# A change to a kernel

A Trainium2 kernel in Tile for eight cores. Each change is traced through the code before it is run; then its result is given, and at the end why.

## The inputs

From the reference program:

~~~python
D_MODEL = 1024
BATCH = 1
SEQ = 512
DEPTH = 2
N_META = 16
EXPAND = 2
D_INNER = EXPAND * D_MODEL
N_A = DEPTH // 2
N_B = DEPTH - N_A
GLA_HEADS = 4
GLA_DK_TOTAL = D_INNER // 2
GLA_HEAD_K = GLA_DK_TOTAL // GLA_HEADS
GLA_HEAD_V = D_INNER // GLA_HEADS
GLA_GATE_RANK = 16
GLA_GATE_NORMALIZER = 16.0
GLA_CHUNK = 16
GLA_IN_COLS = 2 * GLA_DK_TOTAL + D_INNER + GLA_GATE_RANK + D_INNER
FOX_HEADS = 16
FOX_HEAD_DIM = D_INNER // FOX_HEADS
FOX_BLOCK = 128
FOX_IN_COLS = 2 * D_INNER
KV_COLS = 2 * D_INNER + FOX_HEADS
RMS_EPS = 1e-6
NEG_INF = -1e30
kernel_name = "gla_fox_yoco_meta_hybrid"
_drawn_inputs = setup_float32
def setup_float32(seed: int = 0) -> dict:
    key = jax.random.key(0)
    ks = jax.random.split(key, 16)
    f32 = jnp.float32
    nrm = lambda k, shape, scale: jax.random.normal(k, shape, f32) * scale
    return {
        "x": nrm(ks[0], (BATCH, SEQ, D_MODEL), 1.0),
        "meta_tokens": nrm(ks[1], (N_META, D_MODEL), 1.0),
        "norm_g": 1.0 + nrm(ks[2], (DEPTH, D_MODEL), 0.02),
        "gla_w_in": nrm(ks[3], (N_A, D_MODEL, GLA_IN_COLS), D_MODEL ** -0.5),
        "gla_w_gate_up": nrm(ks[4], (N_A, GLA_GATE_RANK, GLA_DK_TOTAL), GLA_GATE_RANK ** -0.5),
        "gla_b_gate": nrm(ks[5], (N_A, GLA_DK_TOTAL), 0.02),
        "gla_head_norm_g": 1.0 + nrm(ks[6], (N_A, GLA_HEAD_V), 0.02),
        "gla_w_out": nrm(ks[7], (N_A, D_INNER, D_MODEL), 0.5 * D_INNER ** -0.5),
        "kv_norm_g": 1.0 + nrm(ks[8], (D_MODEL,), 0.02),
        "fox_w_kv": nrm(ks[9], (D_MODEL, KV_COLS), D_MODEL ** -0.5),
        "fox_b_forget": nrm(ks[10], (FOX_HEADS,), 0.02),
        "fox_w_in": nrm(ks[11], (N_B, D_MODEL, FOX_IN_COLS), D_MODEL ** -0.5),
        "fox_w_out": nrm(ks[12], (N_B, D_INNER, D_MODEL), 0.5 * D_INNER ** -0.5),
        "final_norm_g": 1.0 + nrm(ks[13], (D_MODEL,), 0.02),
    }
def setup_float32(seed=0):
    import zlib
    import numpy as np
    out = dict(_drawn_inputs(seed))
    spreads = {}
    factors = {'norm_g': 4.274,
     'gla_b_gate': 8.0,
     'gla_head_norm_g': 8.0,
     'kv_norm_g': 8.0,
     'fox_b_forget': 8.0,
     'final_norm_g': 2.746}
    for name, (base, spread) in spreads.items():
        noise = np.random.default_rng([zlib.crc32(name.encode()), seed]).standard_normal(out[name].shape)
        drawn = base * np.exp(spread * noise) if base else spread * noise
        out[name] = __import__('jax').numpy.asarray(drawn.astype(out[name].dtype))
    for name, factor in factors.items():
        out[name] = (out[name] * factor).astype(out[name].dtype)
    return out
def setup_inputs():
    return {k: jnp.asarray(v).astype(jnp.bfloat16) for k, v in setup_float32(0).items()}
~~~

## The kernel

This version passes the check below. Parts that the changes do not touch are left out, as marked.

~~~python
from contextlib import ExitStack
import numpy as np
import ml_dtypes
import concourse.bass as bass
import concourse.tile as tile
from concourse import mybir
ACT = mybir.ActivationFunctionType
ALU = mybir.AluOpType
BF = mybir.dt.bfloat16
F16 = mybir.dt.float16
F32 = mybir.dt.float32
U16 = mybir.dt.uint16
L = 528
HALF = 264
N = 88
M = 11
EPS = 1e-6
ALL8 = ("core_a", "core_b", "hbm")
HEAD4 = ("core_a", "core_b")
def input_shard_spec():
    return {
        "gla_w_gate_up": (None, None, HEAD4),
        "gla_b_gate": (None, HEAD4),
        "gla_w_out": (None, HEAD4, None),
        "fox_b_forget": (ALL8,),
        "fox_w_out": (None, ALL8, None),
    }
QI, QD, QL32, QL64 = 0, N, 2 * N, 2 * N + 32
KD, KL64, KL32 = 2 * N + 56, 3 * N + 56, 3 * N + 120
ETOT = 3 * N + 152
# ... lines 31 to 47 left out
def _pack(parts, dt):
    off, cols, o = {}, [], 0
    for k, v in parts.items():
        off[k] = (o, v.shape[1])
        o += v.shape[1]
        cols.append(v)
    return off, np.concatenate(cols, 1).astype(dt)
def _consts16():
    te, trem = _tables()
    a = np.arange(N)
    tri = (np.arange(128)[:, None] <= a[None, :]).astype(np.float64)
    return _pack({"te": te, "trem": trem, "id": np.eye(128), "tri": tri}, np.float16)
def _constsbf():
    neg = np.where(np.arange(N)[None, :] > np.arange(128)[:, None], 1e30, 0.0)
    return np.concatenate([np.eye(128), neg], 1).astype(ml_dtypes.bfloat16)
def _half_table():
    t = np.zeros((2, 128, N + 1))
    a = np.arange(N)
    t[1, a, a] = 1.0
    t[0, a[16:], a[16:]] = 1.0
    t[0, N + np.arange(16), np.arange(16)] = 1.0
    t[1, :, N] = 1.0
    return t.reshape(256, N + 1).astype(np.float16)
def _own_table():
    t = np.zeros((8, 128, 2 * M))
    m = np.arange(M)
    for c in range(8):
        t[c, c * M + m, m] = 1.0
        t[c, N + m, M + m] = 1.0
    return t.reshape(1024, 2 * M).astype(ml_dtypes.bfloat16)
def _sel_table():
    t = np.zeros((128, 2 * N))
    p = np.arange(N)
    t[8 + p % 8, p] = 1.0
    t[p[:, None], N + p[None, :]] = p[:, None] // 8 == p[None, :] // 8
    return t.astype(ml_dtypes.bfloat16)
class Plan:
    HOP = 0.17
    def __init__(self, arrivals, resources, fill):
        self.fill = fill
        self.window = 0.25
        self.lean = {"ACT": 0.0, "DVE": 0.0, "POOL": 0.0}
        self.free = {}
        self.time = dict(arrivals)
        self.res = {k: [0.0] * n for k, n in resources.items()}
        self.chains = []
    def add(self, gen, prio, after=0.0):
        self.chains.append([list(prio), gen, after, None, next(gen), (after, None)])
    def start(self, chain):
        engs, durs, deps, acq, rel, sig = chain[4]
        low = 0.0
        base, on = chain[5] if "^" in deps else chain[2:4]
        for d in deps:
            if d == "^":
                continue
            if d.lstrip("?") not in self.time:
                return None
            if d[0] == "?":
# ... lines 106 to 115 left out
        for eng, dur in zip(engs, durs):
            t = base + (self.HOP if on not in (None, eng) else 0.03 if eng == "PE" else 0.12)
            t = max(t, self.free.get(eng, 0.0), low)
            cost = t + dur + (self.lean[eng] if len(engs) > 1 else 0.0)
            if best is None or cost < best[0]:
                best = (cost, t, eng, dur)
        return best[1:]
    def run(self):
        while self.chains:
            cand = [(self.start(c), i) for i, c in enumerate(self.chains)]
            cand = [(x, i) for x, i in cand if x is not None]
            assert cand, [c[4] for c in self.chains]
            first = min(x[0] for x, i in cand)
            (t, eng, dur), i = min(((x, i) for x, i in cand if x[0] <= first + self.window),
                                   key=lambda x: (self.chains[x[1]][0][0], x[0][0]))
            c = self.chains[i]
            engs, durs, deps, acq, rel, sig = c[4]
            if eng == "PE":
                self.fill(t - self.free.get(eng, 0.0))
            end = t + dur
            self.free[eng] = end
            for a in acq:
                self.res[a].sort()
                self.res[a].pop(0)
            for a in rel:
                a, _, lag = a.partition("@")
                self.res[a].append(end + float(lag or 0))
            for a in sig:
                a, _, lag = a.partition("@")
                self.time[a] = end + float(lag or 0)
            if "^" not in deps:
                c[5] = (c[2], c[3])
            if "^" not in deps or end >= c[2]:
                c[2], c[3] = end, eng
            if len(c[0]) > 1:
                c[0].pop(0)
            try:
                c[4] = c[1].send(eng)
            except StopIteration:
                self.chains.pop(i)
def step(eng, dur, deps="", acq="", rel="", sig=""):
    durs = dur if isinstance(dur, tuple) else (dur,)
    return eng.split("/"), durs, deps.split(), acq.split(), rel.split(), sig.split()
ORDER = [
# ... lines 160 to 309 left out
AFTER = [
# ... lines 311 to 321 left out
SLACK = (0.1, -0.1)
def pe(cols):
    return cols / 1950.0
def kernel(tc, ins, outs):
    nc = tc.nc
    out = outs[0]
    V, S, T, G = nc.vector, nc.scalar, nc.tensor, nc.gpsimd
# ... lines 329 to 335 left out
    with ExitStack() as ctx:
        P = ctx.enter_context(tc.sbuf_pool(name="persist", bufs=1))
        W = ctx.enter_context(tc.sbuf_pool(name="work", bufs=2))
        PS = ctx.enter_context(tc.psum_pool(name="ps", bufs=1))
        def bank(shape, dt=F32):
            return PS.tile(shape, dt, tag="mm", name="mm", bufs=7)
# ... lines 342 to 345 left out
        def q_sync(dst, src):
            nc.sync.dma_start(out=dst, in_=src)
        def wload(dst, src):
            nc.sync.dma_start(out=dst, in_=src.rearrange("(k p) c -> p k c", p=128))
        xt = [P.tile([N + 16, 1024], BF, name="x0"), P.tile([N, 1024], BF, name="x1"), P.tile([N, 1024], BF, name="x2")]
# ... lines 351 to 354 left out
        wk = P.tile([128, 8, 256], BF, name="wk", tag="wk")
        wq = P.tile([128, 8, 256], BF, name="wq", tag="wq")
        wv = P.tile([128, 8, 512], BF, name="wv", tag="wv")
        wr = P.tile([128, 8, 512], BF, name="wr", tag="wr")
        wg = P.tile([128, 8, 16], BF, name="wg")
        rows1 = P.tile([16, 128], BF, name="rows1")
        rows = P.tile([20, 128], BF, name="rows")
        kbf = P.tile([128, 128 + N], BF, name="kbf")
        hsel = P.tile([128, N + 1], F16, name="hsel")
        k16 = P.tile([128, c16.shape[1]], F16, name="k16")
        wup = P.tile([17, 256], BF, name="wup")
        S.dma_start(out=rows1[:], in_=ins["norm_g"][:, :].flatten().rearrange("(k p) -> k p", p=128))
        S.dma_start(out=wup[0:16, :], in_=ins["gla_w_gate_up"][0, :, :])
        S.dma_start(out=wg[:], in_=gw[0, :, 4096:4112].rearrange("(k p) c -> p k c", p=128))
        G.dma_start(out=kbf[:], in_=dbf[:, :])
        G.dma_start(out=wup[16:17, :], in_=ins["gla_b_gate"][:, :])
        q_sync(hsel[:], dhalf[bass.ds(half * 128, 128), :])
        q_sync(xt[1][:], xin[0, bass.ds(half * 264 + 72, N), :])
        wload(wk[:], gw[0, :, bass.ds(head * 256 + 1024, 256)])
# ... lines 374 to 385 left out
        w2 = dict((nm, P.tile([128, 8, 256], BF, name="w2" + nm)) for nm in "kq")
        wload(w2["k"][:], kvw[:, bass.ds(voff, 256)])
        wload(w2["q"][:], fw[0, :, bass.ds(voff, 256)])
        w2["v"] = P.tile([128, 8, 258], BF, name="w2v")
        bf_row = P.tile([1, 2], BF, name="bf_row")
        q_sync(bf_row[:], ins["fox_b_forget"][:].rearrange("(o c) -> o c", o=1))
        wo1 = P.tile([128, 4, 1024], BF, name="wo1")
# ... lines 393 to 397 left out
        osel = P.tile([128, 2 * M], BF, name="osel")
        ksel = P.tile([N, 2 * N], BF, name="ksel")
        wo2 = []
        def late_loads():
            yield step("SP", 2.4, "rs21", sig="xo@2.0 ksel@2.2")
            for j in range(2):
                xo.append(P.tile([N + M, 1024], BF, name="xo%d" % j, tag="xo%d" % j))
            xo.append(P.tile([N + M, 1024], BF, name="xo2"))
            q_sync(osel[:], down[bass.ds(cid * 128, 128), :])
            q_sync(xo[0][0:16, :], ins["meta_tokens"][:, :])
            q_sync(xo[0][16:N, :], xin[0, 0:72, :])
            q_sync(xo[0][N:N + M, :], xin[0, bass.ds(cid * M + 248, M), :])
            for j in (1, 2):
                q_sync(xo[j][0:N, :], xin[0, j * N - 16:j * N + N - 16, :])
                q_sync(xo[j][N:N + M, :], xin[0, bass.ds(cid * M + HALF + j * N - 16, M), :])
            q_sync(ksel[:], dsel[0:N, :])
            yield step("SP", 1.6, sig="w2r@2.0")
            w = w2["r"] = P.tile([128, 8, 256], BF, name="w2r")
            wload(w[:], fw[0, :, bass.ds(voff + 2048, 256)])
            yield step("SP", 1.6, "rb00 rb01 rb10 rb11 rb20 rb21", sig="wo2@2.0")
            w = P.tile([128, 2, 1024], BF, name="wo2", tag="wo2")
            wo2.append(w)
            nc.sync.dma_start(out=w[:], in_=ins["fox_w_out"][0, :, :].rearrange("(k p) c -> p k c", p=128))
        def c16v(name, n=None, m=None):
            o, w = o16[name]
            return k16[0:(n or 128), o:o + (m or w)]
        id16 = c16v("id")
        idb = kbf[:, 0:128]
        negm = kbf[:, 128:128 + N]
        ones_bf = P.tile([128, 128], BF, name="ones_bf")
        V.memset(ones_bf[:], 1.0)
        warm = P.tile([128, 256], BF, name="warm")
        V.memset(warm[:], 1.0)
        ones_row = P.tile([1, 128], BF, name="ones_row")
        V.memset(ones_row[:], 1.0)
        epsc = P.tile([128, 1], F32, name="epsc")
        V.memset(epsc[:], EPS)
        epsy = P.tile([128, 1], F32, name="epsy")
        V.memset(epsy[:], EPS / 4096.0)
        wps = PS.tile([128, 512], F32, name="wps")
        def fill(gap):
            cols = int((gap - 0.1) * 1500)
            while cols >= 128:
                c = min(cols, 256)
                T.matmul(wps[:, 0:c], ones_bf[:], warm[:, 0:c], start=True, stop=True)
                cols -= c
        fill(1.3)
        gains = P.tile([128, 36], F32, name="gains")
        gps = bank([128, 16], BF)
        T.transpose(gps[:], rows1[:], idb[0:16, 0:16])
        V.tensor_copy(gains[:, 0:16], gps[:])
        ghead = P.tile([128, 4], F32, name="ghead")
        sflag = P.tile([128, 1], F32, name="sflag")
        V.tensor_copy(sflag[:], hsel[:, N:N + 1])
        ktl = []
        gtl = []
        for b in range(3):
            t = P.tile([128, 2, 5, N], BF, name="ktd%d" % b)
            G.memset(t[:], 0.0)
            ktl.append(t)
            t = P.tile([128, N], F16, name="gtx%d" % b)
            V.memset(t[:], 1.0)
            gtl.append(t)
        KT = P.tile([128, 2, L], F16, name="KT")
        QT = P.tile([128, 2, L], F16, name="QT")
        SR = P.tile([128, 2, L], F16, name="SR")
        xv = P.tile([128, 5, 8, N], F16, name="xv", tag="wv")
        XV = [xv[:, t] for t in range(5)] + [P.tile([128, 8, N], F16, name="xv5", tag="xw0")[:]]
        V2 = [P.tile([N, 256], F16, name="V2_%d" % t) for t in range(6)]
        FL = [P.tile([N, 2, 2], F16, name="FL%d" % t) for t in range(6)]
        CB = P.tile([128, 2, L], F32, name="CB", tag="wq")
        h1 = [P.tile([128, 2 * M, 8], F16, name="h1_%d" % j) for j in range(3)]
        rs1 = [P.tile([128, 8, 64], F16, name="rs1_%d" % i) for i in range(2)]
        rs2 = [P.tile([128, 8, 64], F16, name="rs2_%d" % i) for i in range(2)]
        ra = [P.tile([128, 8, 8 * M], F16, name="ra%d" % j) for j in range(3)]
        rb = [P.tile([128, 2, 8, 8, M], F16, name="rb%d" % j) for j in range(3)]
        rc = [P.tile([128, 8, 8 * M], F16, name="rc%d" % t) for t in range(6)]
        rd = [P.tile([N, 8, 128], BF, name="rd%d" % t) for t in range(6)]
        shared = [t[:] for t in rs1 + rs2 + ra + rb + rc + rd]
        cc = ctx.enter_context(
            tc.collective(replica_groups=[list(range(8))], shared_outs=shared, sems=25))
        def send(dst, src, sem, **kw):
            n = cc.remote_dma_broadcast_einops(dst, src, remote_sem=cc.sems[sem], **kw)
            cc.wait_inc(cc.sems[sem], n, acquire=[dst])
        def evac(eng, dst, src, scale=None):
            if eng == "ACT":
                if scale is None:
                    S.copy(dst, src)
                else:
                    S.activation(dst, src, ACT.Copy, scale=scale)
            elif scale is None:
                V.tensor_copy(dst, src)
            else:
                V.tensor_scalar_mul(dst, src, scale)
        def on(e):
            return G if e == "POOL" else V
        def rstd_from(dst, src, n, inv, eps=None):
            S.activation(dst, src, ACT.Ln, bias=epsc[0:n, :] if eps is None else eps, scale=inv)
            S.activation(dst, dst, ACT.Exp, bias=0.0, scale=-0.5)
        def silu(dst, rp, shape, width, sig, gain=None):
            yield step("DVE", 0.07 + width * 1.04e-3, acq="sil", rel="ps")
            rcl = W.tile([128] + shape, F16, name="sil_r")
            V.tensor_scalar_max(rcl[:], rp, -80.0)
            w = 0.1 + width * 0.83e-3
            yield step("ACT", w)
            e = W.tile([128] + shape, F32, name="sil_e")
            S.activation(e[:], rcl[:], ACT.Exp, scale=-1.0)
            yield step("ACT", w)
            S.activation(e[:], e[:], ACT.Ln, bias=1.0)
            yield step("ACT", w)
            sg = W.tile([128] + shape, F16, name="sil_s")
            S.activation(sg[:], e[:], ACT.Exp, scale=-1.0)
            if gain is None:
                e = yield step("DVE/POOL", (0.07 + width * 0.55e-3, 0.1 + width * 2e-3), rel="sil", sig=sig)
                on(e).tensor_mul(dst, rcl[:], sg[:])
            else:
                e = yield step("DVE/POOL", (0.07 + width * 0.55e-3, 0.1 + width * 2e-3))
                on(e).tensor_mul(sg[:], rcl[:], sg[:])
                e = yield step("DVE/POOL", (0.07 + width * 1.04e-3, 0.1 + width * 2e-3), rel="sil", sig=sig)
                on(e).tensor_mul(dst, sg[:], gain)
        B = [dict() for _ in range(3)]
        def more_gains():
            yield step("PE", 0.12, "rows", acq="ps")
            gps2 = bank([128, 20], BF)
            T.transpose(gps2[:], rows[:], idb[0:20, 0:20])
            yield step("DVE", 0.18, rel="ps", sig="gains")
            V.tensor_copy(gains[:, 16:36], gps2[:])
            V.tensor_scalar_mul(ghead[:], gains[:, 32:36], 1.0 / 64.0)
        bfb = P.tile([N, 2], F32, name="bfb")
        def bias():
            yield step("PE", 0.1, "bfr", acq="ps")
            bp = bank([N, 2])
            T.matmul(bp[:], ones_row[:, 0:N], bf_row[:], start=True, stop=True)
            yield step("DVE", 0.07, rel="ps", sig="bfb")
            V.tensor_copy(bfb[:], bp[:])
        pick = [("hsel", hsel[0:N + 16, 0:N]), ("kbf", idb[0:N, 0:N])]
        def prep0(b):
            d = B[b]
            yield step("PE", pe(704), "x%d " % b + pick[b][0], acq="ps ps")
            tps = []
            for a in range(2):
                tp = bank([128, 4, N])
                tps.append(tp)
                for k in range(4):
                    c = a * 4 + k
                    T.matmul(tp[:, k, :], xt[b][:, c * 128:(c + 1) * 128], pick[b][1], start=True, stop=True)
            xw = d["xw"] = P.tile([128, 8, N], F16, name="xw%d" % b, tag="xw%d" % b)
            for a in range(2):
                e = yield step("ACT/DVE" if a else "DVE", (0.86, 0.43) if a else 0.43, "kbf" + " ^" * a, rel="ps", sig="xw%d" % b if a else "")
                g = gains[:, a * 4:a * 4 + 4]
                if e == "ACT":
                    for k in range(4):
                        S.activation(xw[:, a * 4 + k, :], tps[a][:, k, :], ACT.Copy, scale=g[:, k:k + 1])
                else:
                    V.tensor_mul(xw[:, a * 4:a * 4 + 4, :], tps[a][:], g.unsqueeze(2).broadcast_to([128, 4, N]))
        def norm0(b):
            d = B[b]
            n = N if b else N + 16
            junk = W.tile([n, 1024], BF, name="junk", tag="z")
            rs = P.tile([n, 1], F32, name="xrs%d" % b)
            rq = P.tile([n, 1], F32, name="xrq%d" % b)
            yield step("DVE", 0.6, "x%d" % b)
            xh = xt[b][:, 512:1024]
            V.tensor_tensor_reduce(out=junk[:, 512:1024], in0=xh, in1=xh, op0=ALU.mult, op1=ALU.add, scale=1.0 / 1024.0, scalar=EPS, accum_out=rq[:])
            yield step("ACT", 0.54)
            S.activation(junk[:, 0:512], xt[b][:, 0:512], ACT.Square, accum_out=rs[:])
            yield step("ACT", 0.45)
            rstd_from(rs[:], rs[:], n, 1.0 / 1024.0, rq[:])
            yield step("DVE", 0.15, pick[b][0])
            dg = P.tile([n, N], F16, name="dg%d" % b)
            V.tensor_scalar_mul(dg[:], pick[b][1], rs[:])
            yield step("PE", 0.05, acq="ps")
            bp = bank([128, N])
            T.matmul(bp[:], ones_bf[0:n, :], dg[:], start=True, stop=True)
            e = yield step("ACT/DVE", (0.13, 0.16), rel="ps", sig="rn%d" % b)
            rn = d["rn"] = P.tile([128, N], F16, name="rn%d" % b)
            evac(e, rn[:], bp[:])
            e = yield step("DVE/POOL", (0.46, 1.5), "xw%d" % b, sig="xn%d" % b)
            d["xn"] = P.tile([128, 8, N], F16, name="xn%d" % b)
            on(e).tensor_mul(d["xn"][:], d["xw"][:], rn[:].unsqueeze(1).broadcast_to([128, 8, N]))
        def prep(b):
            d = B[b]
            rows_n = N
            junk = W.tile([N + 16, 1024], BF, name="junk", tag="z")
            rs = P.tile([N, 1], F32, name="xrs%d" % b)
            rq = P.tile([N, 1], F32, name="xrq%d" % b)
            yield step("DVE", 0.6, "x%d" % b)
            xh = xt[b][:, 512:1024]
            V.tensor_tensor_reduce(out=junk[0:rows_n, 512:1024], in0=xh, in1=xh, op0=ALU.mult, op1=ALU.add, scale=1.0 / 1024.0, scalar=EPS, accum_out=rq[0:rows_n, :])
            yield step("ACT", 0.54)
            S.activation(junk[0:rows_n, 0:512], xt[b][:, 0:512], ACT.Square, accum_out=rs[0:rows_n, :])
            yield step("ACT", 0.45)
            rstd_from(rs[0:rows_n, :], rs[0:rows_n, :], rows_n, 1.0 / 1024.0, rq[0:rows_n, :])
            yield step("DVE", 0.15, "kbf")
            dg = P.tile([N, N], F16, name="dg%d" % b)
            V.tensor_scalar_mul(dg[:], idb[0:N, 0:N], rs[:])
            xn = P.tile([128, 8, N], F16, name="xn%d" % b)
            d["xn"] = xn
            yield step("PE", pe(704), acq="ps ps")
            tps = []
            for a in range(2):
                tp = bank([128, 4, N])
                tps.append(tp)
                for k in range(4):
                    c = a * 4 + k
                    T.matmul(tp[:, k, :], xt[b][:, c * 128:(c + 1) * 128], dg[0:rows_n, :], start=True, stop=True)
            for a in range(2):
                yield step("DVE", 0.43, "^" if a else "", rel="ps", sig="xn%d" % b if a else "")
                V.tensor_mul(xn[:, a * 4:a * 4 + 4, :], tps[a][:], gains[:, a * 4:a * 4 + 4].unsqueeze(2).broadcast_to([128, 4, N]))
        def gate(b):
            d = B[b]
            yield step("PE", 0.37, ("xn%d wg" if b > 1 else "xw%d wg") % b, acq="ps")
            xn = d["xn"] if b > 1 else d["xw"]
            gp = bank([16, N])
            for k in range(8):
                T.matmul(gp[:], wg[:, k, :], xn[:, k, :], start=k == 0, stop=k == 7)
            gt = gtl[b]
            if b > 1:
                e = yield step("ACT/DVE", (0.13, 0.16), rel="ps")
                evac(e, gt[0:16, :], gp[:])
            else:
                yield step("DVE", 0.16, "rn%d" % b, rel="ps")
                V.tensor_mul(gt[0:16, :], gp[:], d["rn"][0:16, :])
            yield step("PE", 0.14, "wup", acq="ps")
            lg = bank([N, 256])
            T.matmul(lg[:], gt[0:17, :], wup[:], start=True, stop=True)
            yield step("ACT", 0.27)
            ab = P.tile([N, 256], F32, name="ab%d" % b)
            S.activation(ab[:], lg[:], ACT.Abs)
            yield step("ACT", 0.33)
            S.activation(ab[:], ab[:], ACT.Exp, scale=-1.0)
            yield step("ACT", 0.33)
            S.activation(ab[:], ab[:], ACT.Ln, bias=1.0)
            yield step("DVE", 0.34, rel="ps", sig="la%d" % b)
            la = P.tile([N, 256], F16, name="la%d" % b)
            V.scalar_tensor_tensor(la[:], lg[:], 0.0, ab[:], op0=ALU.min, op1=ALU.subtract)
            d["la"] = la
        def kk(b):
            d = B[b]
            yield step("PE", pe(16 * N), ("xn%d wk" if b > 1 else "xw%d wk") % b, acq="ps")
            xn = d["xn"] if b > 1 else d["xw"]
            kp = bank([128, 2, N])
            for c in range(2):
                for k in range(8):
                    T.matmul(kp[:, c, :], wk[:, k, c * 128:(c + 1) * 128], xn[:, k, :], start=k == 0, stop=k == 7)
            e = yield step("ACT/DVE" if b > 1 else "DVE", (0.2, 0.25) if b > 1 else 0.25, "" if b > 1 else "rn%d" % b, rel="ps", sig="ks%d" % b)
            ks = P.tile([128, 2, N], F16, name="ks%d" % b)
            if b > 1:
                evac(e, ks[:], kp[:])
            else:
                V.tensor_mul(ks[:], kp[:], d["rn"][:].unsqueeze(1).broadcast_to([128, 2, N]))
            d["ks"] = ks
        def vv(b):
            d = B[b]
            yield step("PE", pe(16 * N), "xn%d wv0" % b, acq="ps")
            vp = bank([128, 4, N])
            for c in range(4):
                if c == 2:
                    yield step("PE", pe(16 * N), "wv1")
                for k in range(8):
                    T.matmul(vp[:, c, :], wv[:, k, c * 128:(c + 1) * 128], d["xn"][:, k, :], start=k == 0, stop=k == 7)
            e = yield step("ACT/DVE", (0.36, 0.44), rel="ps")
            vt = W.tile([128, 4, N], F16, name="vt", tag="u")
            evac(e, vt[:], vp[:], 1.0 / 16.0)
            yield step("PE", 0.28, "k16", acq="ps")
            vq = bank([N, 512], F16)
            for c in range(4):
                T.transpose(vq[:, c * 128:(c + 1) * 128], vt[:, c, :], id16)
            e = yield step("ACT/DVE", (0.48, 0.33), rel="ps", sig="vs%d" % b)
            vs = P.tile([N, 512], F16, name="vs%d" % b)
            evac(e, vs[:], vq[:])
            d["vs"] = vs
        def rem(b):
            d = B[b]
            yield step("PE", 0.3, "la%d ks%d k16" % (b, b), acq="ps ps ps")
            la, ks = d["la"], d["ks"]
            er = bank([N, 256])
            T.matmul(er[:], c16v("trem", N), la[:], start=True, stop=True)
            ktp = bank([N, 256], F16)
            for i in range(2):
                T.transpose(ktp[:, i * 128:(i + 1) * 128], ks[:, i, :], id16)
            dps = bank([128, 2])
            oe = o16["te"][0] + QI + N - 1
            for i in range(2):
                T.matmul(dps[:, i:i + 1], la[:, i * 128:(i + 1) * 128], k16[0:N, oe:oe + 1], start=True, stop=True)
            yield step("ACT", 0.27, acq="ers", rel="ps")
            ers = W.tile([N, 256], F32, name="ers")
            S.activation(ers[:], er[:], ACT.Exp)
            yield step("DVE", 0.34, rel="ps ers", sig="kr%d" % b)
            kr = P.tile([N, 256], F16, name="kr%d" % b)
            V.tensor_mul(kr[:], ktp[:], ers[:])
            d["kr"] = kr
            yield step("ACT", 0.05, rel="ps", sig="dec%d" % b)
            dec = P.tile([128, 2], F32, name="dec%d" % b)
            S.activation(dec[:], dps[:], ACT.Exp)
            d["dec"] = dec
        def state(b):
            d = B[b]
            yield step("PE", pe(1024), "kr%d vs%d" % (b, b) + (" ?st%d0 ?st%d1 ?dec%d" % (b - 1, b - 1, b) if b else ""), acq="ps ps")
            sps = []
            for i in range(2):
                sp = bank([128, 512])
                T.matmul(sp[:], d["kr"][:, i * 128:(i + 1) * 128], d["vs"][:], start=True, stop=True)
                sps.append(sp)
            st = P.tile([128, 2, 512], F16, name="st%d" % b)
            d["st"] = st
# ... lines 704 to 711 left out
        def handoff(i):
            yield step("POOL", 0.1, "st2%d" % i, sig="rs1%d@0.85" % i)
            send(rs1[i][:], B[2]["st"][:, i, :].rearrange("p (r f) -> p r f", f=64), i, rearrange="R p S f -> S p R f")
            s2 = P.tile([128, 1024], F16, name="s2_%d" % i, tag="xo%d" % i)[:, 0:512].rearrange("p (h s f) -> p h s f", h=4, s=2)
            ev = rs1[i][:].rearrange("p (h s) f -> p h s f", s=2)[:, :, 0, :]
            for s in range(2):
                e = yield step("ACT/DVE", (0.32, 0.14), "rs1%d" % i + " ^" * s)
                evac(e, s2[:, :, s, :], ev)
            yield step("POOL", 0.1, sig="rs2%d@0.85" % i)
            send(rs2[i][:], s2.rearrange("p h s f -> p (h s) f"), 20 + i, rearrange="R p S f -> S p R f")
        def carry(b):
            yield step("DVE", 0.13, "dec%d" % (b - 1) + (" sc1" if b == 2 else ""), sig="sc%d" % b)
            sc = P.tile([128, 2], F32, name="sc%d" % b)
            if b == 1:
                V.tensor_scalar_mul(sc[:], B[0]["dec"][:], sflag[:])
            else:
                V.tensor_mul(sc[:], B[1]["sc"][:], B[1]["dec"][:])
            B[b]["sc"] = sc
        def qq(b):
            d = B[b]
            yield step("PE", pe(16 * N), "xn%d wq" % b, acq="ps")
            qp = bank([128, 2, N])
            for c in range(2):
                for k in range(8):
                    T.matmul(qp[:, c, :], wq[:, k, c * 128:(c + 1) * 128], d["xn"][:, k, :], start=k == 0, stop=k == 7)
            e = yield step("ACT/DVE", (0.2, 0.25), rel="ps", sig="q%d" % b)
            q = P.tile([128, 2, N], F16, name="qs%d" % b)
            evac(e, q[:], qp[:])
            d["q"] = q
        def ee(b):
            d = B[b]
            yield step("PE", pe(2 * ETOT), "la%d k16" % b, acq="ps ps")
            es = P.tile([128, 2, ETOT], F32, name="es%d" % b)
            d["es"] = es
# ... lines 746 to 754 left out
        def lv(b):
            d = B[b]
            e = yield step("DVE/POOL", (0.6, 1.15), "q%d es%d ks%d" % (b, b, b), sig="lv%d" % b)
            q, ks, es, kt, E = d["q"], d["ks"], d["es"], ktl[b], on(e)
            d["ql32"] = P.tile([128, 2, 32], BF, name="ql32_%d" % b)
            d["ql64"] = P.tile([128, 2, 24], BF, name="ql64_%d" % b)
            E.tensor_mul(d["ql64"][:], q[:, :, 64:N], es[:, :, QL64:QL64 + 24])
            E.tensor_mul(d["ql32"][:], q[:, :, 32:64], es[:, :, QL32:QL32 + 32])
            E.tensor_mul(kt[:, :, 3, 0:64], ks[:, :, 0:64], es[:, :, KL64:KL64 + 64])
            E.tensor_mul(kt[:, :, 4, 0:32], ks[:, :, 0:32], es[:, :, KL32:KL32 + 32])
        def qix(b):
            d = B[b]
            e = yield step("DVE/POOL", (0.26, 0.45), "q%d es%d" % (b, b), sig="qi%d" % b)
            qi = P.tile([128, 2, N], F16, name="qi%d" % b)
            qx = P.tile([128, 2, N], F16, name="qx%d" % b)
            d["qi"], d["qx"] = qi, qx
            on(e).tensor_mul(qi[:], d["q"][:], d["es"][:, :, QI:QI + N])
            e = yield step("DVE/POOL", (0.26, 0.45), "sc%d" % b if b else "", sig="qx%d" % b)
            sc = d["sc"][:].unsqueeze(2).broadcast_to([128, 2, N]) if b else sflag[:].unsqueeze(1).broadcast_to([128, 2, N])
            on(e).tensor_mul(qx[:], qi[:], sc)
        def aa(b):
# ... lines 776 to 779 left out
            qd = P.tile([128, 2, N], BF, name="qd%d" % b)
# ... lines 781 to 798 left out
            at = P.tile([N, N], F16, name="at%d" % b)
            V.tensor_mul(at[:], ap[:], c16v("tri", N))
            d["at"] = at
        def rr(b):
            d = B[b]
            yield step("PE", pe(16 * N), "xn%d wr0 wr1 ?gains" % b, acq="ps")
            rp = bank([128, 4, N])
            for c in range(4):
                if c == 2:
                    yield step("PE", pe(16 * N))
                for k in range(8):
                    T.matmul(rp[:, c, :], wr[:, k, c * 128:(c + 1) * 128], d["xn"][:, k, :], start=k == 0, stop=k == 7)
            sr = P.tile([128, 4, N], F16, name="sr%d" % b)
            d["sr"] = sr
            yield from silu(sr[:], rp[:], [4, N], 4 * N, "sr%d" % b, ghead[:].unsqueeze(2).broadcast_to([128, 4, N]))
        def orms(b):
            d = B[b]
            yield step("ACT", 0.36, "u%d" % b, rel="ps", sig="sq%d" % b)
            sq = W.tile([128, 4, N], BF, name="sq")
            S.activation(sq[:], d["op"][:], ACT.Square, scale=1.0 / (64.0 * 512.0 ** 0.5))
            yield step("PE", pe(4 * N), acq="ps")
            ssp = bank([128, N])
            for c in range(4):
                T.matmul(ssp[:], ones_bf[:], sq[:, c, :], start=c == 0, stop=c == 3)
            yield step("ACT", 0.17)
            rs = d["rs"] = P.tile([128, N], F32, name="ors%d" % b)
            S.activation(rs[:], ssp[:], ACT.Ln, bias=epsy[:])
            yield step("ACT", 0.17, rel="ps", sig="ors%d" % b)
            S.activation(rs[:], rs[:], ACT.Exp, scale=-0.5)
        def oy(b):
            d = B[b]
            yield step("PE", pe(4 * N * (5 if b else 3)), "vs%d at%d qi%d qx%d" % (b, b, b, b) + (" st%d0 st%d1" % (b - 1, b - 1) if b else "") + " rs20 rs21 ?sr%d ?gains" % b, acq="ps", sig="op%d" % b)
            s0 = [rs2[i][:].rearrange("p r f -> p (r f)") for i in range(2)]
            op = bank([128, 4, N])
            for c in range(4):
                T.matmul(op[:, c, :], d["vs"][:, c * 128:(c + 1) * 128], d["at"][:], start=True, stop=False)
                if b:
                    for i in range(2):
                        T.matmul(op[:, c, :], B[b - 1]["st"][:, i, c * 128:(c + 1) * 128], d["qi"][:, i, :], start=False, stop=False)
                for i in range(2):
                    T.matmul(op[:, c, :], s0[i][:, c * 128:(c + 1) * 128], d["qx"][:, i, :], start=False, stop=i == 1)
            d["op"] = op
            yield step("DVE", 0.44, "sr%d gains" % b, sig="u%d" % b)
            u = W.tile([128, 4, N], F16, name="u", tag="u")
            V.tensor_mul(u[:], op[:], d["sr"][:])
            yield step("PE", pe(16 * N), "wo1", acq="ps ya")
            ys = []
            def ymm(hf):
                y = bank([128, 4, N])
                for k in range(4):
                    for c in range(4):
                        kc = (hf * 4 + k) * 128
                        T.matmul(y[:, k, :], wo1[:, c, kc:kc + 128], u[:, c, :], start=c == 0, stop=c == 3)
                ys.append(y)
            ymm(0)
            yield step("PE", pe(16 * N), acq="ps")
            ymm(1)
            ya = W.tile([128, N, 8], F16, name="ya", tag="ya", bufs=3)
            for hf in range(2):
                yield step("DVE", 0.44, "ors%d" % b + " ^" * hf, rel="ps")
                V.tensor_mul(ya[:, :, hf * 4:hf * 4 + 4], tok_major(ys[hf]), d["rs"][:].unsqueeze(2).broadcast_to([128, N, 4]))
            yield step("POOL", 0.1, rel="ya@1.0", sig="ra%d@1.0" % b)
            send(ra[b][:], ya[:].rearrange("p (s t) k -> p s (t k)", t=M), 2 + b, rearrange="R p S f -> S p R f")
        def tok_major(y):
            return y[:].rearrange("p k n -> p n k")
        XR = {}
        XB = []
        def resid(j):
            yield step("PE", 0.2, "xo", acq="ps")
            xp = bank([128, 2 * M, 8])
            for k in range(8):
                T.matmul(xp[:, :, k], xo[j][:, k * 128:(k + 1) * 128], osel[0:N + M, :], start=True, stop=True)
            e = yield step("ACT/DVE", (0.2, 0.25), rel="ps", sig="xr%d" % j)
            XR[j] = P.tile([128, 2 * M, 8], BF, name="xr%d" % j)
            evac(e, XR[j][:], xp[:])
        def rms_steps(h, m, out):
            yield step("ACT", 0.2, rel="")
            sq = W.tile([128, 2 * M, 8], BF, name="hsq", bufs=4)
            S.activation(sq[:, 0:m, :], h, ACT.Square)
            yield step("PE", 0.2, acq="ps")
            sp = bank([128, m])
            for k in range(8):
                T.matmul(sp[:], ones_bf[:], sq[:, 0:m, k], start=k == 0, stop=k == 7)
            yield step("ACT", 0.42, rel="ps")
            rstd_from(out, sp[:], 128, 1.0 / 1024.0)
        def owner1(j):
            m = 2 * M
            yield step("PE", pe(40 * m), "xr%d ra%d" % (j, j), acq="ps")
            hp = bank([128, m, 8])
            flat = hp[:].rearrange("p t k -> p (t k)")
            T.matmul(flat, idb, XR[j][:].rearrange("p t k -> p (t k)"), start=True, stop=False)
            for i in range(4):
                T.matmul(flat, id16, ra[j][:, 2 * i:2 * i + 2, :].rearrange("p h f -> p (h f)"), start=False, stop=i == 3)
            r = P.tile([128, m], F32, name="hr%d" % j)
            yield from rms_steps(hp[:], m, r[:])
            yield step("DVE", 0.25)
            if not XB:
                XB.append(P.tile([128, 2048], F16, name="xb", tag="wo2"))
# ... lines 897 to 906 left out
        def fold(nm, g0):
            c = 258 if nm == "v" else 256
            for k in range(8):
                yield step("POOL", 0.57, "gains w2" + nm, sig="f" + nm if k == 7 else "")
                w = w2[nm]
                t = w2s[nm] = w[:].bitcast(F16)
                G.tensor_mul(t[:, k, :], w[:, k, :], gains[:, g0 + k:g0 + k + 1].broadcast_to([128, c]))
        def both(t, j):
            return t.rearrange("p c (h n) -> p c h n", h=2)[:, :, :, j * N:(j + 1) * N]
        def proj(nm, j):
            x = rb[j]
            yield step("PE", pe(16 * 2 * N / 2), "rb%d0 rb%d1 f%s" % (j, j, nm), acq="ps")
            pp = bank([128, 2, 2, N])
            for c in range(2):
                if c:
                    yield step("PE", pe(16 * 2 * N / 2))
                for k in range(8):
                    T.matmul(pp[:, c].rearrange("p h (r t) -> p h r t", t=M), w2s[nm][:, k, c * 128:(c + 1) * 128], x[:, :, :, k, :], start=k == 0, stop=k == 7)
# ... lines 925 to 932 left out
        def relay(t):
            e = yield step("DVE/POOL", (0.25, 0.9), "rb%d%d" % (t % 3, t // 3), sig="xv%d" % t)
            on(e).tensor_copy(XV[t].rearrange("p k (r t) -> p k r t", t=M), rb[t % 3][:, t // 3].rearrange("p r k t -> p k r t"))
        def vproj(t):
            yield step("PE", pe(2064), "xv%d fv bfb" % t, acq="ps", sig="vp%d" % t)
            vf = bank([N, 258])
            VP[t] = vf
# ... lines 940 to 942 left out
            f = P.tile([N, 2], F32, name="f%d" % t)
            ab = P.tile([N, 2], F32, name="fa%d" % t)
# ... lines 945 to 957 left out
        def vevac(t):
            e = yield step("ACT/DVE", (0.28, 0.34), "vp%d f%d" % (t, t), rel="ps", sig="V%d" % t)
            evac(e, V2[t][:], VP[t][:, 0:256])
        VP = {}
        def cum(t):
# ... lines 963 to 970 left out
            for h in range(2):
                if not t:
                    evac(e, CB[:, h, t0:mk], cp[:, h, :])
                elif e == "ACT":
# ... lines 975 to 977 left out
        PP = {}
        SM, DN, PT = {}, {}, {}
        FREE, SLOT = list(range(4)), {}
        U2W = 12 * N
        WR = P.tile([128, U2W + 4 * 6 * N], F16, name="wr2", tag="wr")
        U = {}
        def scores(t, h):
# ... lines 985 to 987 left out
            need = " ".join("K%d" % j for j in range(min(t, 2) + 1)) + " Q%d" % (t % 3)
            yield step("PE", pe(mk + N), need + " ?CB%d" % t, acq=" ".join(["ps"] * len(segs)) + " p")
            sps = []
            for a, e in segs:
                sp = bank([N, e - a])
                has = e == mk
                T.matmul(sp[:], QT[:, h, t0:mk], KT[:, h, a:e], start=True, stop=not has)
                if has:
                    T.matmul(sp[:, t0 - a:e - a], idb[0:N, 0:N], negm[0:N, :], start=False, stop=True)
                sps.append(sp)
            yield step("DVE", 0.08 + 0.19 * (len(segs) - 1) + mk * 1.04e-3, "CB%d" % t, acq="z", rel=" ".join(["ps"] * len(segs)))
            z = W.tile([N, L], F32, name="z", tag="z")
            mx = W.tile([N, 2], F32, name="mx", bufs=4)
# ... lines 1001 to 1005 left out
            p = W.tile([N, L], F16, name="p", bufs=4)
            if t not in SM:
                SM[t] = W.tile([N, 2], F32, name="sm", bufs=6)
            S.activation(p[:, 0:mk], z[:, 0:mk], ACT.Exp, bias=mx[:, last:last + 1], scale=-1.0, accum_out=SM[t][:, h:h + 1])
            PP[t, h] = p
        def norm(t):
            yield step("DVE", 0.07, "e%d0 e%d1" % (t, t))
            V.reciprocal(SM[t][:], SM[t][:])
            e = yield step("DVE/POOL", (0.26, 0.45), sig="n%d" % t)
            DN[t] = W.tile([N, 2, N], F16, name="dn", bufs=6)
            on(e).tensor_mul(DN[t][:], id16[0:N, 0:N].unsqueeze(1).broadcast_to([N, 2, N]), SM[t][:].unsqueeze(2).broadcast_to([N, 2, N]))
        def tr(t, h):
            mk = t * N + N
            nb = 1 + (t == 5)
            yield step("PE", pe(mk), "n%d" % t, acq="ps pts" + " ps" * (nb - 1), rel="p@0.2")
            p, dn = PP[t, h], DN[t]
            slot = SLOT[t, h] = FREE.pop(0)
# ... lines 1023 to 1034 left out
        def pv(t):
            t0 = t * N
            mk = t0 + N
            yield step("PE", pe(2 * mk), "pt%d0 pt%d1 " % (t, t) + " ".join("V%d" % i for i in range(t + 1)) + " ?SR%d" % (t % 3), acq="ps", rel="pts pts")
            op = bank([128, 2, N])
            FREE.extend([SLOT[t, 0], SLOT[t, 1]])
            for h in range(2):
                for j in range(t + 1):
                    T.matmul(op[:, h, :], V2[j][:, h * 128:(h + 1) * 128], PT[t, h][:, j, :], start=j == 0, stop=j == t)
            yield step("DVE", 0.26, "SR%d" % (t % 3), rel="ps", sig="uu%d" % t)
            U[t] = WR[:, t * 2 * N:(t + 1) * 2 * N].rearrange("p (h n) -> p h n", h=2)
            V.tensor_mul(U[t], op[:], SR[:, :, t0:mk])
        def y2(t):
            yield step("PE", pe(8 * N), "uu%d wo2" % t, acq="ps ya")
            yb = W.tile([128, N, 8], F16, name="yb", tag="ya", bufs=3)
            ys = []
            for hf in range(2):
                if hf:
                    yield step("PE", pe(8 * N), acq="ps")
                y = bank([128, 4, N])
                for k in range(4):
# ... lines 1056 to 1065 left out
        GT, SUM = [], []
        def tail_consts():
            yield step("PE", 0.07, "ksel rows", acq="ps")
            g = bank([N, 128])
            T.matmul(g[:], ksel[0:20, 0:N], rows[:], start=True, stop=True)
            e = yield step("ACT/DVE", (0.17, 0.2), rel="ps")
            GT.append(P.tile([N, 128], F32, name="gt"))
            evac(e, GT[0][:], g[:])
            e = yield step("DVE/POOL", (0.15, 0.3), sig="gT")
            SUM.append(P.tile([N, N], F32, name="sum"))
            on(e).tensor_copy(SUM[0][:], ksel[0:N, N:2 * N])
        def owner2(t):
            j, h = t % 3, t // 3
            yield step("PE", pe(9 * 128), "rc%d h1%d" % (t, j), acq="ps")
            hp = bank([N, 128])
            T.matmul(hp[:], h1[j][:, h * M:(h + 1) * M, :].rearrange("p t k -> p (t k)"), id16, start=True, stop=False)
# ... lines 1082 to 1084 left out
            sq = W.tile([N, 128], BF, name="sq2")
            ss = W.tile([N, 1], F32, name="ss2", bufs=6)
# ... lines 1087 to 1091 left out
            r = W.tile([N, 1], F32, name="r2", bufs=6)
            rstd_from(r[:], sp[:], N, 1.0)
            yield step("DVE", 0.27, rel="ps")
            xf = P.tile([N, 128], BF, name="xf%d" % t)
            V.scalar_tensor_tensor(xf[:], hp[:], r[:], GT[0][:], op0=ALU.mult, op1=ALU.mult)
            yield step("POOL", 0.1)
            send(rd[t][:], xf[:], 14 + t, repeat="R p f -> S p R f")
            yield step("SP", 0.5, sig="rd%d@1.15" % t)
        def final(t):
            yield step("SP", 1.0, "rd%d" % t)
            if t == 0:
                nc.sync.dma_start(out=out[0, 6:72, :].flatten().rearrange("(r q d) -> q r d", r=6, d=128), in_=rd[0][:, 2:8, :])
                nc.sync.dma_start(out=out[0, 0:6, :].flatten().rearrange("(q d) -> q d", d=128), in_=rd[0][40:N, 1, :])
            else:
                nc.sync.dma_start(out=out[0, t * N - 16:t * N + N - 16, :].flatten().rearrange("(r q d) -> q r d", r=8, d=128), in_=rd[t][:])
        plan = Plan(
            dict(x0=4.2, kbf=3.9, hsel=4.35, wg=4.15, x1=5.15, x2=7.45, wk=6.9, wup=5.2, wv0=9.0, k16=9.6, wv1=11.2, rows=6.9,
                 wq=12.8, wr0=14.4, wr1=16.0, w2k=17.6, w2q=19.2, bfr=19.4, wo1=22.5, w2v=24.5),
            dict(ps=7, ers=2, sil=2, ya=3, z=2, p=4, pts=4),
            fill)
        chains = []
        for b in range(3):
            chains += ([prep(b)] if b > 1 else [prep0(b), norm0(b)]) + [gate(b), kk(b), vv(b), rem(b), state(b)]
        chains += [handoff(0), handoff(1)]
        chains.append(more_gains())
        chains += [carry(1), carry(2)]
        for b in range(3):
            chains += [oy(b), orms(b), resid(b), owner1(b), qq(b), ee(b), lv(b), aa(b), qix(b), rr(b)]
        chains += [late_loads(), bias()]
        for nm, g0 in (("k", 16), ("q", 8), ("v", 16), ("r", 8)):
            chains.append(fold(nm, g0))
        chains.append(tail_consts())
        for t in range(8):
            if t < 3:
                chains += [proj("k", t), proj("q", t)]
            if t < 6:
                chains += [relay(t), vproj(t), vevac(t), cum(t), scores(t, 0), scores(t, 1)]
            if t and t < 4:
                chains += [proj("r", t - 1)]
            if t and t < 7:
                chains += [norm(t - 1), tr(t - 1, 0), tr(t - 1, 1), pv(t - 1), y2(t - 1)]
            if t > 1:
                i = t - 2
                chains += [owner2(i), final(i)]
        for i, c in enumerate(chains):
            plan.add(c, ORDER[i] if ORDER else [i], AFTER[i] if AFTER else 0.0)
        plan.window, plan.lean["ACT"] = SLACK
        plan.free["PE"] = 3.5
        with tc.manual_schedule():
            plan.run()
~~~

## The check

Each version is built for the chip and then run in the instruction-level simulator with its race detector on. The run must end, and the outputs must be finite and agree with the reference within bounds. A version can fail by a data race, a semaphore race, a deadlock, NaN or inf, wrong values, a read of memory that it has not written, or a refusal by the build. The simulator fills memory that was never written with NaN and refuses most reads of bytes that still belong to an earlier tile. Tile gives a tile its slot at its first write; tiles of one tag take their slots in the order in which the code first writes them, while other ready work may be reordered; a deadlock over slots is found when the kernel is built. The race detector takes semaphore waits and drains, with what follows from them, as order. Queue order serves between TensorE's matmuls and transposes, except in the row-tile case below; on another engine it does not order a compute instruction's write after an earlier compute instruction's read, whatever the distance. It also counts as data races, when nothing orders them, two engines on one PSUM bank and 32-partition quadrant, reads included; two matmuls from different row tiles of one tiling mode into one bank and quadrant; and two Pool instructions in which different Q7 cores both read or both write the same 16 partitions, the cores being counted from each operand's start partition. A wait on an engine's compute instruction covers its earlier compute instructions. Most reads of SBUF or PSUM bytes last written under another tensor's name are refused, padding included.

## Change 1, to the kernel above

~~~diff
--- before.py
+++ after.py
@@ -443,12 +443,8 @@
                 cols -= c
         fill(1.3)
         gains = P.tile([128, 36], F32, name="gains")
-        gps = bank([128, 16], BF)
-        T.transpose(gps[:], rows1[:], idb[0:16, 0:16])
-        V.tensor_copy(gains[:, 0:16], gps[:])
         ghead = P.tile([128, 4], F32, name="ghead")
         sflag = P.tile([128, 1], F32, name="sflag")
-        V.tensor_copy(sflag[:], hsel[:, N:N + 1])
         ktl = []
         gtl = []
         for b in range(3):
@@ -533,7 +529,7 @@
         pick = [("hsel", hsel[0:N + 16, 0:N]), ("kbf", idb[0:N, 0:N])]
         def prep0(b):
             d = B[b]
-            yield step("PE", pe(704), "x%d " % b + pick[b][0], acq="ps ps")
+            yield step("PE", 0.58, "x%d " % b + pick[b][0], acq="ps ps")
             tps = []
             for a in range(2):
                 tp = bank([128, 4, N])
@@ -563,9 +559,11 @@
             S.activation(junk[:, 0:512], xt[b][:, 0:512], ACT.Square, accum_out=rs[:])
             yield step("ACT", 0.45)
             rstd_from(rs[:], rs[:], n, 1.0 / 1024.0, rq[:])
-            yield step("DVE", 0.15, pick[b][0])
+            yield step("DVE", 0.15 if b else 0.22, pick[b][0])
             dg = P.tile([n, N], F16, name="dg%d" % b)
             V.tensor_scalar_mul(dg[:], pick[b][1], rs[:])
+            if not b:
+                V.tensor_copy(sflag[:], hsel[:, N:N + 1])
             yield step("PE", 0.05, acq="ps")
             bp = bank([128, N])
             T.matmul(bp[:], ones_bf[0:n, :], dg[:], start=True, stop=True)
@@ -606,7 +604,7 @@
                 V.tensor_mul(xn[:, a * 4:a * 4 + 4, :], tps[a][:], gains[:, a * 4:a * 4 + 4].unsqueeze(2).broadcast_to([128, 4, N]))
         def gate(b):
             d = B[b]
-            yield step("PE", 0.37, ("xn%d wg" if b > 1 else "xw%d wg") % b, acq="ps")
+            yield step("PE", 0.37 if b else 0.68, ("xn%d wg" if b > 1 else "xw%d wg") % b, acq="ps")
             xn = d["xn"] if b > 1 else d["xw"]
             gp = bank([16, N])
             for k in range(8):
@@ -657,7 +655,7 @@
                 for k in range(8):
                     T.matmul(vp[:, c, :], wv[:, k, c * 128:(c + 1) * 128], d["xn"][:, k, :], start=k == 0, stop=k == 7)
             e = yield step("ACT/DVE", (0.36, 0.44), rel="ps")
-            vt = W.tile([128, 4, N], F16, name="vt", tag="u")
+            vt = W.tile([128, 4, N], F16, name="vt", tag="u", bufs=4)
             evac(e, vt[:], vp[:], 1.0 / 16.0)
             yield step("PE", 0.28, "k16", acq="ps")
             vq = bank([N, 512], F16)
@@ -839,7 +837,7 @@
                     T.matmul(op[:, c, :], s0[i][:, c * 128:(c + 1) * 128], d["qx"][:, i, :], start=False, stop=i == 1)
             d["op"] = op
             yield step("DVE", 0.44, "sr%d gains" % b, sig="u%d" % b)
-            u = W.tile([128, 4, N], F16, name="u", tag="u")
+            u = W.tile([128, 4, N], F16, name="u", tag="u", bufs=4)
             V.tensor_mul(u[:], op[:], d["sr"][:])
             yield step("PE", pe(16 * N), "wo1", acq="ps ya")
             ys = []
@@ -1136,6 +1134,10 @@
         for i, c in enumerate(chains):
             plan.add(c, ORDER[i] if ORDER else [i], AFTER[i] if AFTER else 0.0)
         plan.window, plan.lean["ACT"] = SLACK
-        plan.free["PE"] = 3.5
+        plan.free["PE"] = 3.9
+        plan.free["DVE"] = 4.2
         with tc.manual_schedule():
+            gps = bank([128, 16], BF)
+            T.transpose(gps[:], rows1[:], idb[0:16, 0:16])
+            V.tensor_copy(gains[:, 0:16], gps[:])
             plan.run()
~~~

### Trace

1. The hunks, in order.
   - (a) The `gps` transpose and the copies into `gains[:, 0:16]` and `sflag` leave the setup code. The bank is tag "mm".
   - (b) The `prep0` PE estimate becomes 0.58.
   - (c) In `norm0`, b = 0 gets a DVE estimate of 0.22 and the `sflag` copy from `hsel[:, N:N+1]`.
   - (d) The `gate` estimate for b > 0 stays 0.37 and b = 0 becomes 0.68, by the text `0.37 if b else 0.68`.
   - (e) and (f) `vt` and `u`, tag "u" of pool `W`, get `bufs=4`.
   - (g) `plan.free` starts PE at 3.9 and DVE at 4.2. The `gps` bank, transpose and copy now stand inside `tc.manual_schedule()` before `plan.run()`.

2. Hunk (a) with (g): does any reader of `gains[:, 0:16]` come before its writer? The readers visible are `prep0` (`g = gains[:, a * 4:a * 4 + 4]`), `prep(2)` and `fold` (columns g0 + k: 8 to 15 for "q" and "r", 16 to 23 for "k" and "v"). All of them are generators. `plan.add` calls `next(gen)`, which runs only up to the first `yield step`, so no instruction of theirs is emitted at that point. The first such point in `prep0` comes before its `bank` call, and in `norm0` only tile objects are made before it. The bodies run from `plan.run()`, after the three new lines. Columns 16 to 35 are written by `more_gains`, unchanged. The writer of columns 0 to 15 therefore precedes every reader in the traced code, and the dependency is on the tile itself, which yields the semaphore.

3. Operands of the moved transpose: `gps` is bf16 [128, 16], `rows1` is bf16 [16, 128] and the identity is `idb[0:16, 0:16]` from `kbf`. All three are bf16. Even counts (16) with unit step keep each pair in one word, which the Trainium skill's PSUM page asks of a two-byte transpose. `rows1` is filled by an `S.dma_start` and `kbf` by a `G.dma_start`, both emitted earlier, and TensorE waits on those. Neither DMA depends on a PE or DVE instruction, so this head of the PE stream cannot wait in a circle.

4. PSUM slots: do seven "mm" slots still match `ps=7`? `gps` is not counted by the plan. It is the first "mm" tile written, slot 0 say. Planned tiles 1 to 6 take the other slots: `prep0(0)` takes two, for example. The seventh planned tile needs either a slot released by an earlier planned tile or slot 0. Slot 0 is freed by `V.tensor_copy(gains[:, 0:16], gps[:])`, which stands ahead of every planned DVE instruction and needs only the transpose. The matmul that reuses it simply waits for that copy. `wps` is one more bank: 7 + 1 = 8. No cycle arises.

5. A PE-to-DVE collision on the `gps` bank: the transpose and the copy are tied by a read-after-write, and reuse is tied by the release. The `fill` matmuls write `wps`, a different bank. That suspicion is settled.

6. Hunk (c): is `sflag` written before all its reads? The printed reads are `carry(1)`, `V.tensor_scalar_mul(sc[:], B[0]["dec"][:], sflag[:])`, and `qix(0)`, `sflag[:].unsqueeze(1).broadcast_to(...)`.
   - `carry(1)` needs `dec0`. That is signalled in `rem(0)`, which needs `la0 ks0`. `kk(0)` signals `ks0` in a step that needs `rn0`.
   - `rn0` is signalled two yields after the `sflag` copy in the same chain `norm0(0)`, so the copy is already emitted.
   - `qix(0)` needs `q0 es0`. `q0` comes from `qq(0)`, which needs `xn0`, the last signal of `norm0(0)`, again after the copy.
   
   `qix` may run on Pool. The tile's read-after-write then gives a cross-engine semaphore. In `state`, partly left out, an unseen line may use `sflag`. Its printed first step needs `kr0 vs0`, which also follow `rn0`.

7. Is the copy itself legal? `hsel` is [128, 89] fp16 and the slice is [128, 1]. `sflag` is [128, 1] fp32 in SBUF, so the VectorE cast is lawful. The step's dependency is `pick[0][0]`, "hsel". The DMA fills all 128 partitions of `hsel`, so nothing unwritten is read, and Tile waits for the DMA whatever the estimate. The neighbour before it, the `dg` multiply, reads `hsel[0:104, 0:88]` and writes `dg`. The copy writes only `sflag`, so the two share no written bytes. For b = 1 and b = 2 no second write of `sflag` occurs: `if not b` guards it, and `prep(2)` has none.

8. Hunks (e) and (f): both visible users of tag "u" now say 4, at 4 · 88 · 2 = 704 B per slot. Growth is 2 · 704 = 1408 B per partition. Two more slots can only move a slot wait later. Each `vt` is released after the four transposes into `vq`, each `u` after `ymm(1)`. Across the six tiles `vt` 0 to 2 and `u` 0 to 2, the fifth first write needs one of the first four tiles to be released. `oy` needs `vs%d`, signalled after the `vt` transposes were emitted. With `rs20 rs21` needed too, `vt0` to `vt2` are read before `u0` is written, because `rs2` follows `st2`, which needs `vs2`. The fifth tile, `u1`, then takes a `vt` slot, already released. Space: a rough sum of the printed tiles comes to about 201,700 B against about 208 KiB. With left-out tiles the exact total cannot be formed, and the growth is small.

9. Hunks (b), (d), (g): estimates alone change the order. Could a new order break something outside the plan's accounting? Tag "z" holds `junk` without an acquire. The third `junk` comes from `prep(2)` and needs `x2` at 7.45. The first two belong to `norm0(0)` and `norm0(1)`, with `x0` at 4.2 and `x1` at 5.15. DVE starts at 4.2, so `norm0(0)` squares at about 5 to 6 and `norm0(1)` soon after. Their last `junk` accessor is the ACT `Square`, emitted before about 7.5 under any small shift. Tags "xw0" (`xv5`), "wv" (`xv`) and "wq" (`CB`) are retaken only from `relay` and `cum`, which wait on the exchange of `rb`, after the last readers of the early tiles.

10. Does `fill` misbehave with PE at 3.9? The gap passed is t − 3.9, smaller than before, so fewer warm-up matmuls are issued. They write `wps` by TensorE only, and nothing reads it. The list `ORDER` (left out) is indexed by chain number, and the number of chains is unchanged; each `yield step` count is also the same, so priorities pop as before.

11. Weighing: no fault is found on the printed lines. The riskiest new access is the late `sflag` read in `carry(1)` and `qix(0)`. It is closed by `"" if b > 1 else "rn%d" % b` in `kk`, by the `xn%d` dependency in `qq`, and by the copy's place before `rn0` in `norm0`. A residual chance lies in the reordered schedule with its unseen lines. The forecast is that this version passes.

Verdict before the run: it passes the check (chance of passing: 89 in 100).

### Result

The version passed the check.

## Why change 1 passed

A near version deadlocked:

~~~text
concourse.bass_interp.DeadlockException: Deadlock detected!
Tile u_1103 (needed by I-1104, InstTensorTensor from kernel.py::841) is waiting for a slot of tag 'u' (without tag= or offset=, a tile's tag is its name) of pool 'work' (bufs=2); all of that tag's slots are held by u_1048, u_1074.
If the tiles on a line above must be live at the same time, raise bufs= for their tag or give some of them another tag.
Core 0, ins I-1109, InstMatmult from kernel.py::849 deadlocked waiting for instruction I-1104, InstTensorTensor from kernel.py::841 to complete in instruction I-1109
[cut]
~~~

From that version to this one:

~~~diff
--- before.py
+++ after.py
@@ -656,5 +656,5 @@
                     T.matmul(vp[:, c, :], wv[:, k, c * 128:(c + 1) * 128], d["xn"][:, k, :], start=k == 0, stop=k == 7)
             e = yield step("ACT/DVE", (0.36, 0.44), rel="ps")
-            vt = W.tile([128, 4, N], F16, name="vt", tag="u")
+            vt = W.tile([128, 4, N], F16, name="vt", tag="u", bufs=4)
             evac(e, vt[:], vp[:], 1.0 / 16.0)
             yield step("PE", 0.28, "k16", acq="ps")
@@ -838,5 +838,5 @@
             d["op"] = op
             yield step("DVE", 0.44, "sr%d gains" % b, sig="u%d" % b)
-            u = W.tile([128, 4, N], F16, name="u", tag="u")
+            u = W.tile([128, 4, N], F16, name="u", tag="u", bufs=4)
             V.tensor_mul(u[:], op[:], d["sr"][:])
             yield step("PE", pe(16 * N), "wo1", acq="ps ya")
~~~

The place most easily broken is tag "u" of pool `W`. `Plan` meters `ps`, `ers`, `sil`, `ya`, `z`, `p` and `pts`, but no resource stands for "u". In `oy`, `u` is written at `V.tensor_mul(u[:], op[:], d["sr"][:])` and read by `ymm(0)` and, after another `yield step`, `ymm(1)`, so nothing in the plan stops three `u` tiles being open together.

The near version had the same schedule code with the default of two slots. Its message has u_1103 waiting while u_1048 and u_1074 hold both, and I-1109, a matmul of `ymm`, waiting for I-1104, the write of u_1103. Likely a remaining `ymm` read of an older `u` stood behind I-1109 on TensorE, so no slot could be freed; the message does not print that reader.

With `bufs=4` on both `vt` and `u`, the six tiles fit. `oy` needs `rs20 rs21`; these follow `st2` and so `vs2`, and all three `vt` transposes are issued before any `u`. Three open `u` tiles then need three of four slots. The rule comes from the message: a tile waits while all its tag's slots are held.

The unchanged kernel passed with two slots; likely its own order closed a `u` earlier. `ORDER` is not printed.

On a chip. No chip run of this version is shown, and a pass in the simulator leaves that open.

The trace in hindsight. The forecast was right. Step 8 comes nearest to what decided it: the `vt` tiles are finished with before any `u` is written, through `vs%d` and `rs20 rs21`, which leaves the four slots to the three `u` tiles. That ordering holds with two slots as well, so the count of slots made the difference. 

Step 8 follows the fifth tile only. The sixth, the last `u`, finds another `vt` slot free in the same way. It also does not ask what two slots would do, so the three simultaneously open `u` tiles stay unnamed, and step 11 ranks the `sflag` read above them.

Steps 9 and 10 rest partly on estimated times, on `ORDER` and on the left-out part of `start`; step 8's signal for `st2` lies in the left-out part of `state`. The pass settles those doubts for this schedule in the simulator.

To carry over. When a change shifts duration estimates that set the issue order, count for each pool tag that the planner does not meter how many tiles can be open before the first one's last reader is issued, and compare that with `bufs`.
